# A change to a kernel

A Trainium2 kernel in raw Bass. Each change is traced through the code before it is run; then its result is given, and at the end why.

## The inputs

From the reference program:

~~~python
D_MODEL = 1024
BATCH = 1
SEQ = 512
DEPTH = 1
GRID_W = 64
CTX_LEN = 256
M_HEADS = 8
M_QK_DIM = 64
M_V_DIM = 128
M_QK = M_HEADS * M_QK_DIM
M_V = M_HEADS * M_V_DIM
M_CHUNK = 64
H_HEADS = 8
H_K_DIM = 128
H_V_DIM = 128
H_K = H_HEADS * H_K_DIM
H_V = H_HEADS * H_V_DIM
H_CHUNK = 16
FFN_HIDDEN = 2816
N_MOD = 9
EPS = 1e-6
PROJ_SIZES = (M_QK, M_QK, M_V, M_V, 2 * M_HEADS, 2 * M_HEADS,
              H_K, 2 * H_K, H_V, H_V, D_MODEL, D_MODEL)
ATTN_HEADS = 8
KV_HEADS = 2
HEAD_DIM = 64
Q_PER_KV = ATTN_HEADS // KV_HEADS
ATTN_WIDTH = ATTN_HEADS * HEAD_DIM
KV_WIDTH = KV_HEADS * HEAD_DIM
SSM_WIDTH = D_MODEL - ATTN_WIDTH
SSM_GROUP = 16
SSM_GROUPS = SSM_WIDTH // SSM_GROUP
SSM_STATE = 64
CMP_BLOCK = 32
CMP_STRIDE = 16
CMP_HIDDEN = 256
SEL_BLOCK = 64
SEL_TOPN = 16
WINDOW = 512
Q_BLOCK = 128
FORCE_SCORE = 1.0e4
ROPE_THETA = 10000.0
FFN_DIM = 2816
CONV_WIDTH = 3
NORM_EPS = 1e-6
IN_WIDTH = ATTN_WIDTH + 6 * KV_WIDTH + 3 * ATTN_HEADS + SSM_WIDTH
def setup_inputs(seed=0):
    out = dict(first_inputs(seed))
    for name, value in second_inputs(seed + 1).items():
        if name != "x":
            out[name + "_2"] = value
    return out
def setup_inputs(seed=0):
    import zlib
    import numpy as np
    out = dict(_drawn_inputs(seed))
    spreads = {}
    factors = {'lam_re_2': 200.0,
     'lam_im_2': 32.24,
     'log_step_2': 38.008,
     'b_re_2': 36.68,
     'b_im_2': 38.072,
     'c_re_2': 37.624,
     'c_im_2': 37.152}
    for name, (base, spread) in spreads.items():
        noise = np.random.default_rng([zlib.crc32(name.encode()), seed]).standard_normal(out[name].shape)
        drawn = base * np.exp(spread * noise) if base else spread * noise
        out[name] = jnp.asarray(drawn.astype(out[name].dtype))
    for name, factor in factors.items():
        out[name] = (out[name] * factor).astype(out[name].dtype)
    return out
~~~

## The kernel

This version passes the check below. Parts that the changes do not touch are left out, as marked.

~~~python
import math
from contextlib import ExitStack
import numpy as np
import concourse.bass as bass
from concourse import mybir
F32 = mybir.dt.float32
FR = mybir.dt.float32r
U8 = mybir.dt.uint8
ALU = mybir.AluOpType
ACT = mybir.ActivationFunctionType
AX = mybir.AxisListType
D = 1024
KT = 8
TL = 512
# ... lines 15 to 25 left out
VEC = [
# ... lines 27 to 33 left out
    ("b_glu", 4), ("g_attn", 4), ("g_ssm", 4), ("conv_w", 132), ("conv_b", 44),
# ... lines 35 to 122 left out
def lay_out(a):
# ... lines 124 to 186 left out
    vec = {
# ... lines 188 to 201 left out
        "b_glu": cols(f["b_glu_2"][0]), "g_attn": cols(f["attn_norm_g_2"][0]),
# ... lines 203 to 212 left out
class Signal:
    def __init__(self, sem, by=1):
        self.sem, self.by, self.n, self.value = sem, by, 0, {}
    def of(self, *event):
        self.n += self.by
        if self.value.setdefault(event, self.n) != self.n:
            raise ValueError(f"{event} happens twice")
        return self.sem, self.by
    def at(self, *event):
        return self, self.value.get(event, 0)
# ... lines 223 to 230 left out
    def wait_ge(self, signal, value):
        if self.counting:
            return
        if value <= 0:
            raise ValueError(f"no such event of {signal.value}")
        if self.met.get(id(signal), 0) < value:
            self.met[id(signal)] = value
            self.e.wait_ge(signal.sem, value)
class Ring:
    def __init__(self, bufs):
        self.bufs, self.of = list(bufs), {}
# ... lines 242 to 248 left out
        self.of[key] = i
        return self.bufs[i]
    def give(self, key, *events):
        self.free.append((self.of[key], events))
# ... lines 253 to 271 left out
def build(nc, dr, out_dram, ctx):
    signals, rings = [], []
    def sig(name, by=1):
        signals.append(Signal(ctx.enter_context(nc.semaphore(name)), by))
        return signals[-1]
    def ring(bufs):
        rings.append(Ring(bufs))
        return rings[-1]
# ... lines 280 to 283 left out
    def al(name, n, dt=F32):
        c = nc.sbuf_tensor(f"{name}{count[0]}", [128, n], dt)
        count[0] += 1
        t = c.__enter__()
        held.append(c)
        return t[:, :]
# ... lines 290 to 292 left out
    def pair(name, nk, T):
        return tuple(al(name, nk * T, FR).rearrange("p (k t) -> p k t", k=nk) for _ in range(2))
    def halves_of():
        return ring([(al("wh", 2048, FR), al("wl", 2048, FR)) for _ in range(2)])
    def rows(ap, k):
        return ap.rearrange("p (k t) -> p k t", k=k)
    WRL = al("wl", SLOT * NSLOT, FR)
# ... lines 300 to 312 left out
    def vec(n):
        o, c = VOFF[n]
        return VECS[:, o:o + c]
# ... lines 316 to 326 left out
    a1l, a1c, aml, amc, a2l, b1a, b2a = [sm(8) for _ in range(7)]
    h1l, h1c, h2l = [sm(8) for _ in range(3)]
    s5c = {n: sm(32) for n in ("ls", "ph", "fr", "fi", "mag8", "ph8")}
    lb, olb, mx, e0, e1 = [sm(16).rearrange("p (d h) -> p d h", d=2) for _ in range(5)]
# ... lines 331 to 342 left out
    CB = [al("cb", 1024) for _ in range(2)]
# ... lines 344 to 348 left out
    Q1X = [al("q", TL) for _ in range(KT)]
    al("other", KT * TL)
    Q1C = [al("q", TC) for _ in range(KT)]
# ... lines 352 to 354 left out
    f1_tmp = [al("t", 512) for _ in range(3)]
# ... lines 356 to 360 left out
    def twice(name, n):
        r = al(name + "r", n, FR)
        back_to(len(held) - 1)
        return r, al(name, n)
    X1H, X1L = al("x1h", KT * TL, FR), None
    X1L, XMF = twice("x1l", KT * TL)
    x1h, x1l, xmf = rows(X1H, KT), rows(X1L, KT), rows(XMF, KT)
    after_x1 = len(held)
    C1H, C1L = al("c1h", KT * TC, FR), al("c1l", KT * TC, FR)
    c1h, c1l = rows(C1H, KT), rows(C1L, KT)
    after_c1 = len(held)
    VB = [al("v", 6 * 256).rearrange("p (i c) -> p i c", i=6) for _ in range(2)]
    after_v = len(held)
    HGW = [al("wh", 2048, FR) for _ in range(2)]
    after_hgw = len(held)
    SB = [al("s", 512) for _ in range(2)]
    after_s = len(held)
    HD = [{n: al("hd", w) for n, w in (("q", 512), ("gs", 512), ("b0", 768), ("b1", 768), ("k0", 768), ("k1", 768))}
          for _ in range(2)]
    DD = [{n: al("dd", w) for n, w in (("qi", 512), ("kn", 768), ("S", 512), ("dc", 4))} for _ in range(2)]
    AT = [al("at", 512) for _ in range(2)]
    OS = [al("os", 512) for _ in range(2)]
    back_to(after_s)
    al("other", 4096)
    XMS = al("xms", KT * TL)
    xms = rows(XMS, KT)
    back_to(after_s)
    qt = rows(al("qt", 4 * TL), 4)
    after_qt = len(held)
    mn = [None, None] + AT
    yc = [DD[0]["kn"][:, 256 * i:256 * i + 256] for i in range(3)]
    BR = XC[:, 0:1024]
    KS = XC[:, 1024:1792]
    EB = [X[:, 1024 * i:1024 * i + 1024] for i in range(4)]
    xsave, xmsave, hhsave = [nc.dram_tensor(n, (128, 4096), F32, kind="Internal").ap() for n in ("latents", "mixed", "hgrn")]
    HN = X
    hn = rows(HN, 4)
    kw = HN[:, 0:2048].rearrange("p (d i c) -> p d i c", d=2, i=2)
    kn = rows(HN[:, 2048:3072], 2)
    VM = al("vm", 6 * 1032)
    vm = VM.rearrange("p (i h c) -> p i h c", i=6, h=8)
    kt = rows(al("kt", 4 * TL), 4)
    Mr = al("mr", 512)
    gC, wC, uC, wcC = al("gc", 256), al("wc", 256), al("uc", 256), al("wcc", 128)
    gCv, wCv, uCv = [z.rearrange("p (i r) -> p i r", i=4) for z in (gC, wC, uC)]
    wcv = wcC.rearrange("p (i r) -> p i r", i=2)
    csl = al("cs", 2 * 4 * 129).rearrange("p (d j c) -> p d j c", d=2, j=4)
    A3 = al("a", 1280)
    back_to(after_hgw)
    WG = al("wg", 1024)
    wi, gu = WG[:, 0:512], WG[:, 512:1024]
    back_to(after_c1)
    GR4 = al("gr", 4 * 768)
    G, LFs, Bq, gr = [GR4[:, 768 * i:768 * i + 768] for i in range(4)]
    back_to(after_x1)
    NBS = al("nb", 2048)
    MGW = [al("wh", 2048, FR) for _ in range(2)]
    cols4 = sm(6)
    mxc, nmc, mC = cols4[0:64, 0:1], cols4[0:64, 1:2], cols4[0:64, 2:3]
    BR2, BK = XC[:, 0:1024], XC[:, 1024:1536]
    DN = [sm(2) for _ in range(2)]
    al("other", 1024)
    HHL, HHF = twice("hhl", 8 * TL)
    HHH = al("hhh", 8 * TL, FR)
    HML, HMF = twice("hml", 8 * TL)
    HMH = al("hmh", 8 * TL, FR)
    SV2 = al("sv", 2048)
    hhl, hhf, hhh, hml, hmf, hmh = [rows(z, 8) for z in (HHL, HHF, HHH, HML, HMF, HMH)]
    sv = [z[:, 512 * i:512 * i + 512] for z in (XC, SV2) for i in range(4)]
    ssq = sm(32)
    back_to(base)
    Q2 = [[al("q", TL) for _ in range(KT)] for _ in range(2)]
    back_to(base)
    al("other", 4 * 2048)
    Q3 = [al("q", TL) for _ in range(KT)]
    back_to(base)
    f2_x = pair("xs", KT, TL)
    f2_tmp = [al("t", 512) for _ in range(4)]
    f2_hid = pair("h", max(GR2), TL)
    f2_tmp += [al("t", 512) for _ in range(2)]
    f2_half = halves_of()
    S5C = al("s5c", NCST2 - NCSTA)
    POW = al("pow", 4 * 32 * (CH + 1)).rearrange("p (s g m) -> p s g m", s=4, g=32)
    SB5 = [al("sb5", 512).rearrange("p (m g c) -> p m g c", m=4, g=8) for _ in range(2)]
    B1, B2_, BM, BT = [al("bb", 128).rearrange("p (g c) -> p g c", g=8) for _ in range(4)]
    T5 = al("t5", 4736)
    A1 = al("a1", 1024)
    KO = A1[0:16, :]
    NIL = al("nil", 512)
    tab5 = nc.dram_tensor("s5_tables", (4, 128, 4736), F32, kind="Internal").ap()
    lag5 = nc.dram_tensor("s5_lags", (16, 32, 256), F32, kind="Internal").ap()
    uh5 = nc.dram_tensor("s5_u", (4, 128, 512), F32, kind="Internal").ap()
    yh5 = nc.dram_tensor("s5_y", (4, 128, 512), F32, kind="Internal").ap()
    back_to(base)
    bn = [al("t", 512) for _ in range(3)]
    x2h = rows(al("x2h", KT * TL, FR), KT)
    back_to(len(held) - 1)
    XM2 = al("xm", KT * TL)
    C2 = al("c2", NCSTA)
    def cst2(n):
        o, c = COFF2[n]
# ... lines 462 to 468 stand in the diff
    K2R, K2 = twice("k2", 4 * TL)
    k2 = K2.rearrange("p (y h t) -> p y h t", y=2, h=2)
    vn = rows(al("vn", 4 * 280), 4)
    XK = al("xk", 2 * 2 * TL)
    xk = XK.rearrange("p (y h t) -> p y h t", y=2, h=2)
    RPR, RPF = twice("rp", 4 * TL)
    RP = [RPF[:, 512 * i:512 * i + 512] for i in range(4)]
    g1 = al("g1", 2 * 2 * 62).rearrange("p (y m c) -> p y m c", y=2, m=2)
    KC, VC = al("kc", 62), al("vc", 128)
    SCc = bn[0][:, 0:248]
    scv = SCc.rearrange("p (h n) -> p h n", h=8)
    PCT = [XM2[:, 1024:2048], XM2[:, 0:1024]]
    PB = RP
    rj = [al("rj", 1024)[:, 0:16 * 62].rearrange("p (j h n) -> p j h n", j=16, h=2) for _ in range(2)]
    back_to(len(held) - 2)
    PTR, PTA = twice("pt", 2048)
    PT = [z.rearrange("p (b h t) -> p b h t", b=8, h=2) for z in (PTA, XM2[:, 2048:4096])]
    c8 = sm(8)
    RC = [sm(8) for _ in range(2)]
    C2M = [sm(2) for _ in range(4)]
    SUM = [sm(8).rearrange("p (y h) -> p y h", y=2) for _ in range(2)]
    RS = [sm(8).rearrange("p (y h) -> p y h", y=2) for _ in range(2)]
    gv = vn[:, :, 256:280].rearrange("p i (h y) -> p i h y", y=3)
    ck2, cv2 = [vec(n).rearrange("p (k d) -> p k d", k=2) for n in ("ck2", "cv2")]
    pe = vec("pe").rearrange("p (y j) -> p y j", y=2)
    al("below", 1188)
# ... lines 495 to 507 stand in the diff
    back_to(base)
    f3_half = halves_of()
    f3_x = pair("xs", KT, TL)
    f3_tmp = [al("t", 512) for _ in range(6)]
    f3_hid = pair("h", max(GR2), TL)
    ZB = [al("z", 512) for _ in range(3)]
    UB = [al("u", 512) for _ in range(3)]
    back_to(base)
    fn = [al("t", 512) for _ in range(3)]
    XO = al("xo", KT * TL)
    xo = rows(XO, KT)
    back_to(0)
    banks = ring([p[:, :] for p in PS])
    slots = ring([WR[:, SLOT * i:SLOT * i + SLOT] for i in range(NSLOT)])
    landed = [sig(f"w{i}", 16) for i in range(NSLOT)]
    ld, xld, cld = sig("ld", 16), sig("xld", 16), sig("cld", 16)
    ldc, ldc2 = sig("ldc", 16), sig("ldc2", 16)
    setup = sig("setup")
    smallA = sig("small_act")
    m8P = sig("m8_pool")
    statA, statV, statP = sig("stat_act"), sig("stat_dve"), sig("stat_pe")
    rowP, rowA = sig("row_pe"), sig("row_act")
    mvV = sig("mv_dve")
    hiA, loV = sig("wsplit_hi"), sig("wsplit_lo")
    nuV, nhA, nlV = sig("norm_u"), sig("norm_hi"), sig("norm_lo")
    upP, dnP = sig("ffn_up"), sig("ffn_down")
    siluA, gateV, gateP = sig("ffn_silu"), sig("ffn_gate"), sig("ffn_gate_pool")
    hidA, hidP = sig("ffn_hid_hi"), sig("ffn_hid_lo")
    accV = sig("ffn_acc")
    convA, convV = sig("conv_act"), sig("conv_dve")
    cgV, cgA = sig("s5_const_dve"), sig("s5_const_act")
    def weight(key):
        i = slots.of.get((key,), 0)
        return slots.bufs[i][:, 0:key[2]], landed[i].at(key)
    def load(e, w, key, *done):
        ap = slots.take(w, key)
        e.dma_start(ap[:, 0:key[2]], dr[key[0]][key[1]][:, 0:key[2]]).then_inc(*landed[slots.of[(key,)]].of(key))
        slots.give((key,), *done)
    def sp_start(e, w):
        e.dma_start(VECS, dr["vec"]).then_inc(*ld.of("vec"))
        for u in range(2):
            load(e, w, ("ada", u, 2048), (rowP, u))
        o = COFF["rmF"][0]
        e.dma_start(CSTS[:, 0:o], dr["cst"][:, 0:o]).then_inc(*ldc.of("cst"))
        e.dma_start(X, dr["x"]).then_inc(*xld.of("x"))
        for u in range(2, 4):
            load(e, w, ("ada", u, 2048), (rowP, u))
        e.dma_start(XC, dr["ctx"]).then_inc(*cld.of("ctx"))
        for u in range(4, 8):
            load(e, w, ("ada", u, 2048), (rowP, u))
        e.dma_start(CSTS[:, o:NCST], dr["cst"][:, o:NCST]).then_inc(*ldc2.of("masks"))
        m = ("m8", 0, 896)
        ap = slots.take(w, m)
        e.dma_start(ap[:, 0:896], dr["m8"]).then_inc(*landed[slots.of[(m,)]].of(m))
        slots.give((m,), (m8P, "m8"))
    def pool_start(e, w):
        ap, there = weight(("m8", 0, 896))
        w.wait_ge(*there)
        e.tensor_copy(M8[:, :], ap).then_inc(*m8P.of("m8"))
    def logs(e):
        e.preload_act_table_set("natural_log_exp_and_others")
    def act_square(e, w, name, src, T, k, sq, gain=1.0):
        e.activation(sq[k], src[:, k, :], ACT.Square, scale=gain).then_inc(*statA.of(name, k))
    def dve_square(e, w, name, T, k, sq):
        if k:
            w.wait_ge(*statA.at(name, 0))
            w.wait_ge(*statA.at(name, k))
            if k >= 2:
                w.wait_ge(*statV.at(name, k - 1))
            e.tensor_tensor(sq[0], sq[0], sq[k], ALU.add).then_inc(*statV.of(name, k))
    def pe_squares(e, w, name, T, n_k, sq, free=None):
        b = banks.take(w, name)
        w.wait_ge(*statV.at(name, n_k - 2))
        mm(e, b[:, 0:T], ones128, sq[0], True, False)
        w.wait_ge(*statA.at(name, n_k - 1))
        mm(e, b[:, 0:T], ones128, sq[n_k - 1], False, True).then_inc(*statP.of(name))
        banks.give((name,), free or (statA, name, "ln"))
    def act_rsqrt(e, w, name, src, T, width, rs):
        e.activation(rs[:, 0:T], src[:, 0:T], ACT.Ln, scale=1.0 / width, bias=eps).then_inc(*statA.of(name, "ln"))
        w.wait_ge(*statA.at(name, "ln"))
# ... lines 588 to 597 left out
    def act_start(e, w):
# ... lines 599 to 611 left out
        logs(e)
# ... lines 613 to 636 left out
    def pe_start(e, w):
# ... lines 638 to 640 left out
        pe_squares(e, w, "x", TL, KT, Q1X)
        pe_rows(e, w, 2, 3)
        pe_squares(e, w, "c", TC, KT, Q1C)
# ... lines 644 to 779 left out
    def split_hi1(e, w, key, high):
        ap, there = weight(key)
        hi = high.take(w, key)
        w.wait_ge(*there)
        e.activation(hi[:, 0:key[2]], ap, ACT.Copy).then_inc(*hiA.of(key))
# ... lines 785 to 787 left out
    def split_lo1(e, w, key, high):
        ap, there = weight(key)
        w.wait_ge(*hiA.at(key))
        e.tensor_tensor(below(key), ap, high(key)[:, 0:key[2]].bitcast(F32), ALU.subtract).then_inc(*loV.of(key))
# ... lines 792 to 820 left out
    def act_norm3(e, w, parts, ybuf):
        for i, ((name, src, T, gain, shift, rs, hi, lo), k) in enumerate(norm_seq(parts)):
            w.wait_ge(*nuV.at(name, k))
            e.activation(hi[:, k, :], ybuf[i % 3][:, 0:T], ACT.Identity,
                         bias=shift[:, k:k + 1]).then_inc(*nhA.of(name, k))
    def ffn_calls(F):
        out, c = [], 0
        for kind, *_ in F.tiles:
# ... lines 829 to 840 left out
    def pe_then(e, w, F):
        for x, name, src, T, sq, gain, free in F.more["then"]:
            pe_squares(e, w, name, T, KT, sq, free)
# ... lines 844 to 864 left out
    def act_ffn(e, w, F):
        hh_, hl_ = F.hid
        for i, (kind, n, q, j, key) in enumerate(F.tiles):
            if 2 <= i + 1 < len(F.tiles):
                split_hi(e, w, F.tiles[i + 1][4], F.more["half"])
            if kind == "out" and n == len(F.groups) - 1:
                if q:
                    act_then(e, w, F, q - 1)
                else:
                    logs(e)
# ... lines 875 to 879 left out
            for x, (xh, xl, T) in enumerate(F.xs):
# ... lines 881 to 886 left out
                else:
                    cw, cb = F.more["conv"]
                    zb, ub = F.more["bufs"]
                    for y in range(2):
# ... lines 891 to 896 left out
                        e.activation(u, b, ACT.Identity, scale=cw[:, 2, f:f + 1],
                                     bias=cb[:, f:f + 1]).then_inc(*convA.of(j, y, "u"))
# ... lines 899 to 920 left out
        if F.more.get("mv"):
            for key in HGK[0:2]:
                split_hi1(e, w, key, hg_hi)
        act_then(e, w, F, 3)
    def dve_ffn(e, w, F):
# ... lines 926 to 933 left out
        for i, (kind, n, q, j, key) in enumerate(F.tiles):
# ... lines 935 to 961 left out
            else:
# ... lines 963 to 965 left out
                if F.more.get("mv") and n == len(F.groups) - 1 and q == 3:
                    for k2_ in HGK[0:2]:
                        split_lo1(e, w, k2_, hg_hi)
# ... lines 969 to 1057 left out
    sil1 = ring(f1_tmp)
# ... lines 1059 to 1091 left out
    hg_hi, mg_hi = ring(HGW), ring(MGW)
# ... lines 1093 to 1101 left out
    def act_mix(e, w):
# ... lines 1103 to 1106 left out
        for k in range(KT):
            src, dst = columns(xms, x1h, k)
            w.wait_ge(*nmV.at("mx", k))
            e.activation(dst, src, ACT.Identity, bias=m1(3)[:, k:k + 1]).then_inc(*pmA.of(k))
# ... lines 1111 to 1134 left out
    def hgrn_items():
        out = [("fill", 0, 0), ("split", value_key(0, 0))] + [("fill", 0, p) for p in (1, 3, 4, 6, 7, 8, 2, 5)]
        out += [("gates", 0), ("fill", 0, 9), ("split", ("whf", 1, 2048)), ("logs", 0)] + [("v", 0, i) for i in range(6)] + [("prep", 0, n) for n in range(LEAD)]
        for h in range(8):
            for i in range(14):
# ... lines 1140 to 1170 left out
                if i == 9 and h < 7:
                    out += [("gates", h + 1)] + fill
                    out += [("split", ("whf", h + 2, 2048))] if h < 6 else []
                    out.append(("logs", h + 1))
# ... lines 1175 to 1238 left out
    def pool_hgrn(e, w):
        w.wait_ge(*nlV.at("mc", KT - 1))
        w.wait_ge(*saveL.at("x"))
        for item, *a in HG:
# ... lines 1243 to 1258 left out
            elif item == "state" and a[2] == 0:
                h, j, _ = a
# ... lines 1261 to 1276 left out
    def act_hgrn(e, w):
        for item, *a in HG:
            if item == "fill":
# ... lines 1280 to 1289 left out
                bias = {"b0": vec("hb_f")[:, h:h + 1], "b1": vec("hb_f")[:, h + 8:h + 9], "q": vec("hb_q")[:, h:h + 1],
# ... lines 1291 to 1298 left out
                e.activation(z[dst][:, o:o + T], banks("fill", h, dst, which)[:, 0:T], ACT.Identity,
                             bias=bias).then_inc(*fA.of(h, dst, which))
                if p == 9:
                    w.wait_ge(*fA.at(h, "gs", "l"))
                    e.activation(SB[0], z["q"], ACT.Sigmoid).then_inc(*fA.of(h, "sq"))
                    e.activation(SB[1], z["gs"], ACT.Sigmoid).then_inc(*fA.of(h, "sg"))
                    logs(e)
            elif item == "logs":
                h, = a
                for j in range(2):
                    b = HD[h % 2][f"b{j}"]
                    e.activation(b, b, ACT.Ln, scale=olb[:, j, h:h + 1], bias=lb[:, j, h:h + 1]).then_inc(*fA.of(h, "ln", j))
            elif item == "gates":
# ... lines 1312 to 1318 left out
                for j in range(2):
                    e.activation(z[f"k{j}"], z[f"b{j}"], ACT.Sigmoid, scale=-1.0).then_inc(*fA.of(h, "k", j))
                    w.wait_ge(*fA.at(h, "k", j))
                    e.activation(z[f"b{j}"], z[f"b{j}"], ACT.Sigmoid).then_inc(*fA.of(h, "b", j))
                w.wait_ge(*fA.at(h, "b", 1))
            elif item == "split":
                split_hi1(e, w, a[0], hg_hi)
# ... lines 1326 to 1354 left out
            elif item == "out":
# ... lines 1356 to 1360 left out
                else:
                    w.wait_ge(*oP.at(h, "m"))
                    e.activation(SB[0], banks("m", h), ACT.Ln, scale=1.0 / 128, bias=eps).then_inc(*oA.of(h, "ln"))
                    w.wait_ge(*oA.at(h, "ln"))
                    e.activation(SB[0], SB[0], ACT.Exp, scale=-0.5).then_inc(*oA.of(h, "exp"))
    def dve_hgrn(e, w):
        for item, *a in HG:
# ... lines 1368 to 1375 left out
            elif item == "logs":
# ... lines 1377 to 1417 left out
            elif item == "split":
                split_lo1(e, w, a[0], hg_hi)
# ... lines 1420 to 1454 left out
                    e.tensor_copy(S[:, order[0], :], bu[:, 0:128]).then_inc(*stV.of(h, j, "S", 0))
# ... lines 1456 to 1462 left out
            elif item == "out" and a[1] == 1:
                h, _ = a
# ... lines 1465 to 1615 left out
    def act_mlstm(e, w):
        split_hi1(e, w, MLW[1], hg_hi)
# ... lines 1618 to 1622 left out
        e.activation(LFs, LFs, ACT.Ln, bias=1.0).then_inc(*gtA.of("ln"))
        logs(e)
        for j in range(2):
            R = slice(32 * j, 32 * j + 32)
            w.wait_ge(*gtV.at("neg", j))
            e.activation(gr[R, 512:768], gr[R, 512:768], ACT.Exp, bias=nmc[R]).then_inc(*gtA.of("wc", j))
            w.wait_ge(*gtV.at("M", j))
            e.activation(wi[R, :], Mr[R, :], ACT.Exp, scale=-1.0, bias=mC[R]).then_inc(*gtA.of("wi", j))
            w.wait_ge(*gtV.at("gu", j))
            e.activation(gu[R, :], gu[R, :], ACT.Exp, scale=-1.0).then_inc(*gtA.of("gu", j))
        for u in range(4):
            hg_hi.give((MLW[u],), (mlP, "v", u, 3))
            split_hi1(e, w, MLW[u + 2], hg_hi)
        for i in range(4):
            w.wait_ge(*mlP.at("k", i))
            e.activation(kt[:, i, :], banks("k", i), ACT.Identity, bias=vec("mb_k")[:, i:i + 1]).then_inc(*mlA.of("k", i))
        for u in range(2):
            hg_hi.give((MLW[4 + u],), (mlP, "kn", u, 1))
        split_hi1(e, w, MGK[0], mg_hi)
        w.wait_ge(*osL[0].at(6))
        w.wait_ge(*osL[1].at(7))
    def dve_mlstm(e, w):
        split_lo1(e, w, MLW[1], hg_hi)
# ... lines 1646 to 1682 left out
        for u in range(4):
# ... lines 1684 to 1689 left out
            split_lo1(e, w, MLW[u + 2], hg_hi)
# ... lines 1691 to 1801 left out
    def act_scan(e, w):
        w.wait_ge(*mlV.at("uC"))
        for item, n in ML:
            h, j = UNIT[n]
            col = 32 * j + h
            if item == "decay":
# ... lines 1808 to 1812 left out
                for i, (o, lo, hi) in enumerate(spans(n)):
                    p = o + 128 * i - lo
                    e.activation(a[:, p:p + 128], NM[:, 128 * i:128 * i + 128], ACT.Exp,
                                 bias=gCv[:, i, col:col + 1]).then_inc(*dcA.of(n, i, 0))
                    if hi - lo > 128:
                        r = (128 * i + 128, 512) if j == 0 else (0, 128 * i)
                        e.activation(a[:, o + r[0] - lo:o + r[1] - lo], NB[:, r[0]:r[1]], ACT.Exp,
                                     bias=gCv[:, i, col:col + 1]).then_inc(*dcA.of(n, i, 1))
# ... lines 1821 to 1841 left out
    def dve_scan(e, w):
        split_lo1(e, w, MGK[0], mg_hi)
# ... lines 1844 to 1890 left out
    def pe_scan(e, w):
        w.wait_ge(*mlV.at("C", 1, 3, 1))
        for item, n in ML[2:]:
# ... lines 1894 to 1904 left out
            elif item == "out":
                a, sp = AB[n % 3], spans(n)
                w.wait_ge(*wtV.at(n, 3))
                for hf in range(2):
                    b = banks.take(w, "i", n, hf)
                    for t in range(2):
                        T = 2 * hf + t
                        ss = list(range(0, T + 1) if j == 0 else range(T, 4))
                        for i in ss:
                            o, lo, hi = sp[i]
                            c = o - lo + 128 * T
                            m = mm(e, b[:, 129 * t:129 * t + 129], a[:, c:c + 128], vm[:, i, h, :], i == ss[0], i == ss[-1])
# ... lines 1917 to 1946 left out
    def act_merge(e, w):
        def begin(key):
            if mg_next(key):
                split_hi1(e, w, mg_next(key), mg_hi)
# ... lines 1951 to 1961 left out
        e.activation(ssq, ssq, ACT.Ln, scale=1.0 / 128, bias=eps).then_inc(*rnA.of("ln"))
        w.wait_ge(*rnA.at("ln"))
        e.activation(ssq, ssq, ACT.Exp, scale=-0.5).then_inc(*rnA.of("exp"))
        for u, key in enumerate(WO):
            if u:
                begin(key)
            for h in (2 * u, 2 * u + 1):
# ... lines 1969 to 1971 left out
                e.activation(SGB[h % 4], banks("wo", h), ACT.Sigmoid, bias=vec("mb_o")[:, h:h + 1]).then_inc(*mgA.of("o", h))
# ... lines 1973 to 1979 left out
        for m, key in enumerate(WG_):
            if m:
                begin(key)
            for j in range(2):
# ... lines 1984 to 1988 left out
                e.activation(SGB[(2 * m + j) % 4], banks("wgg", m, j), ACT.Sigmoid,
                             bias=vec(("mb_gm", "mb_gh")[j])[:, m:m + 1]).then_inc(*mgA.of("g", m, j))
# ... lines 1991 to 1995 left out
        logs(e)
# ... lines 1997 to 2009 left out
    def dve_merge(e, w):
# ... lines 2011 to 2019 left out
        split_lo1(e, w, WO[1], mg_hi)
# ... lines 2021 to 2030 left out
        for u, key in enumerate(WO):
            if u:
                split_lo1(e, w, mg_next(key), mg_hi)
# ... lines 2034 to 2037 left out
        split_lo1(e, w, mg_next(WG_[0]), mg_hi)
# ... lines 2039 to 2044 left out
        for m, key in enumerate(WG_):
            if m:
                split_lo1(e, w, mg_next(key), mg_hi)
            if mg_next(WP[m]):
                split_lo1(e, w, mg_next(WP[m]), mg_hi)
# ... lines 2050 to 2057 left out
        for u, key in enumerate(WM):
            if u < 3:
                split_lo1(e, w, mg_next(key), mg_hi)
# ... lines 2061 to 2076 left out
    def pe_merge(e, w):
        def branch(m_, y, wh, wl):
            name, xh, xl = (("hm", hmh, hml), ("hh", hhh, hhl))[y]
            b = banks.take(w, "wpp", m_, y)
# ... lines 2081 to 2083 left out
            m.then_inc(*mgP.of("p", m_, y))
            banks.give(("wpp", m_, y), (mgV, "s", m_, y))
# ... lines 2086 to 2105 left out
        for m_, key in enumerate(WG_):
            wh, wl = both_parts(w, key, mg_hi)
            for y in range(2):
                b = banks.take(w, "wgg", m_, y)
                for k in range(KT):
                    m = pe_group3(e, b, wh, wl, slice(128 * y, 128 * y + 128), x1h, x1l, k, k == 0, k == KT - 1)
                m.then_inc(*mgP.of("g", m_, y))
                banks.give(("wgg", m_, y), (mgA, "g", m_, y))
            wh, wl = both_parts(w, WP[m_], mg_hi)
            for y in (1, 0):
                branch(m_, y, wh, wl)
# ... lines 2117 to 2128 left out
        pe_squares(e, w, "n2", TL, KT, sv)
# ... lines 2130 to 2294 left out
    sil2 = ring(f2_tmp[0:3])
# ... lines 2296 to 2325 left out
    b2_parts = [("b2", xv, TL, b1a, m2(0), f2_tmp[5], x2h, x2l)]
# ... lines 2327 to 2350 left out
    def act_proj(e, w):
# ... lines 2352 to 2368 left out
        for y in range(2):
            for j in range(1, 16, 2):
                e.activation(rj[y][:, j, :, :], xk[:, y, :, 2 * j:2 * j + 481:16], ACT.Identity,
                             bias=pe[:, y, j:j + 1]).then_inc(*cpA.of("r", y, j))
# ... lines 2373 to 2447 left out
    def pe_b2(e, w):
# ... lines 2449 to 2452 left out
        def project(key, y, name, free, ready=False):
            wh, wl = parts(key)
            b = banks.take(w, "pr", *name)
            for k in range(KT):
                if ready:
                    w.wait_ge(*nlV.at("b2", k))
                m = pe_group3(e, b, wh, wl, slice(128 * y, 128 * y + 128), x2h, x2l, k, k == 0, k == KT - 1)
# ... lines 2460 to 2478 left out
        for y in range(2):
            two = [banks.take(w, "ch", y, m_) for m_ in range(2)]
            w.wait_ge(*cpV.at("r", y, 14))
            w.wait_ge(*cpA.at("r", y, 15))
            for i in range(2):
# ... lines 2484 to 2486 left out
                for m_ in range(2):
                    for j in range(8):
                        m = mm(e, two[m_][:, 0:62], wv[:, j, 128 * m_:128 * m_ + 128],
                               rj[y][:, 8 * i + j, :, :].rearrange("p h n -> p (h n)"), i + j == 0, i == 1 and j == 7)
                    m.then_inc(*cpP.of("h", y, i, m_))
            for m_ in range(2):
                banks.give(("ch", y, m_), (cpA, "g", y, m_))
        def values(half):
            wh, wl = parts(B2K[6 + half], 4)
            for i in range(4):
                b = banks.take(w, "vn", i) if half == 0 else banks("vn", i)
                t = slice(128 * i, 128 * i + 128)
                for k in range(4):
                    kk = 4 * half + k
                    mm(e, b[:, 0:280], x2h[:, kk, t], wh[:, k, :], kk == 0, False)
                    mm(e, b[:, 0:280], x2h[:, kk, t], wl[:, k, :], False, False)
# ... lines 2503 to 2566 left out
    def sp_att(e, w):
# ... lines 2568 to 2576 left out
        for jt in range(5):
            if jt < 4:
# ... lines 2579 to 2581 left out
                for t in range(CH):
                    e.dma_start(U8B[jt % 2][16 * t:16 * t + 16], chunks[t]).then_inc(*u8L[jt % 2].of(jt, t))
# ... lines 2584 to 2593 left out
                for t in range(CH):
                    e.dma_start(LAG[16 * t:16 * t + 16], lag5[:, 8 * jt:8 * jt + 8, 128 - 16 * t:256 - 16 * t]).then_inc(
# ... lines 2596 to 2605 left out
        for u in range(2):
            load(e, w, ("wglu", u, 1024), (glP, 2 * u + 1))
        for u in range(4):
            load(e, w, ("w2o", u, 2048), (glP, "o", 2 * u + 1))
    def act_att(e, w):
        logs(e)
# ... lines 2612 to 2614 left out
        for item, n, *more in B2:
# ... lines 2616 to 2627 left out
            elif item == "exps":
# ... lines 2629 to 2633 left out
                for y in range(2):
                    if n >= 2:
                        w.wait_ge(*tnP.at(n - 2, y))
                    e.activation(PB[(2 * n + y) % 4][:, 0:W], scores(n, y), ACT.Exp, scale=-1.0,
                                 bias=C2M[n % 4][:, y:y + 1],
# ... lines 2639 to 2656 left out
    def pool_att(e, w):
        WP, WQ, CA, c, s, mg = s5_table(T5B)
        for item, n, *more in B2:
            if item == "frame":
                w.wait_ge(*s5V.at(n, "f2"))
                e.tensor_tensor(W5, W5, TA, ALU.add).then_inc(*s5G.of(n, "w"))
# ... lines 2663 to 2674 left out
            elif item == "back":
# ... lines 2676 to 2680 left out
                e.tensor_tensor(XS5[:, :, 1:NC + 1], rows(W5, 8), rows(V5, 8), ALU.subtract).then_inc(*s5G.of(n, "x"))
    def dve_att(e, w):
# ... lines 2683 to 2687 left out
        for item, n, *more in B2:
# ... lines 2689 to 2745 left out
            elif item == "combine":
# ... lines 2747 to 2749 left out
                for o in range(2):
                    e.tensor_copy(mix[64 * o:64 * o + 64, 2 * kv:2 * kv + 2, 128 * i:128 * i + 128],
                                  b[:, :, o, :]).then_inc(*cbV.of(n, o))
            elif item == "frame":
# ... lines 2754 to 2760 left out
                tt(W5, bP, c, ALU.mult).then_inc(*s5V.of(n, "f1"))
# ... lines 2762 to 2764 left out
            elif item == "out5":
# ... lines 2766 to 2768 left out
                e.tensor_tensor_scan(W5, mg, W5, 0.0, ALU.mult, ALU.add).then_inc(*s5V.of(n, "scan_w"))
                w.wait_ge(*s5V.at(n, "scan_w"))
                tt(W5, W5, c, ALU.mult).then_inc(*s5V.of(n, "re"))
# ... lines 2772 to 2776 left out
    def pe_att(e, w):
# ... lines 2778 to 2780 left out
        for item, n, *more in B2:
# ... lines 2782 to 2786 left out
                        m = mm(e, b[:, 31 * h:31 * h + 31], q8[0:64, h, 128 * n:128 * n + 128],
                               KC[0:64, 31 * (h // 4):31 * (h // 4) + 31], True, True)
                    m.then_inc(*cmP.of(n, "s"))
                    banks.give(("cs", n), (cmV, n, "mask"))
                elif s == 2:
                    w.wait_ge(*cmV.at(n, "scaled"))
                    for v in range(2):
                        b = banks.take(w, "ct", n, v)
                        for h in range(4):
                            m = e.transpose(b[0:31, 128 * h:128 * h + 128], SCc[:, 31 * (4 * v + h):31 * (4 * v + h) + 31], ident)
                        m.then_inc(*cmP.of(n, "t", v))
                        banks.give(("ct", n, v), (cmA, n, "t", v))
            elif item == "scores":
                i, h, W = AU[n]
                for y in range(2):
                    if y == 0 or W > 256:
                        banks.take(w, "sc2", n, y)
                    mm(e, scores(n, y), q8[0:64, h, 128 * i:128 * i + 128], k2[0:64, y, h // 4, 0:W], True,
                       True).then_inc(*scP.of(n, y))
            elif item == "exps":
                for y in range(1 if AU[n][2] <= 256 else 2):
                    banks.give(("sc2", n, y), (exA, n, 1))
            elif item == "turned":
                i, h, W = AU[n]
                for y in range(2):
                    if y == 0 or W > 256:
                        banks.take(w, "tn", n, y)
                    p, t = PB[(2 * n + y) % 4], turned(n, y)
                    w.wait_ge(*wtG.at(n, y))
                    for c in range(0, W, 128):
                        m = e.transpose(t[:, c:c + 128], p[:, c:c + 128], ident)
                    m.then_inc(*tnP.of(n, y))
                for y in range(1 if W <= 256 else 2):
                    banks.give(("tn", n, y), (tnA, n, 1))
            elif item == "values":
                H = n // 2
                i, kv = H // 2, H % 2
                if n % 2 == 0:
                    banks.take(w, "val", H)
                c = slice(256 * (n % 2), 256 * (n % 2) + 256)
                o = banks("val", H)[0:64, c]
                w.wait_ge(*cmA.at(i, "t", kv))
                mm(e, o, VC[0:31, 64 * kv:64 * kv + 64], PCT[i % 2][0:31, 512 * kv + c.start:512 * kv + c.stop], True, False)
                w.wait_ge(*tnA.at(2 * n + 1, 1))
                w.wait_ge(*vnV.at(i, "cp"))
                for y in range(2):
                    for s in range(i + 1):
                        m = mm(e, o, vn[:, s, 128 * y + 64 * kv:128 * y + 64 * kv + 64],
                               blocks(2 * n)[:, (i + 1) * y + s, :, :].rearrange("p h t -> p (h t)"), False, y == 1 and s == i)
                m.then_inc(*vlP.of(n))
            elif item == "combine":
                banks.give(("val", n), (cbV, n, 1))
            elif item == "in":
                WP, WQ, CA, c, s, mg = s5_table(T5B)
                w.wait_ge(*inL.at(n))
                w.wait_ge(*u8L[n % 2].at(n, CH - 1))
                for name, wv in (("P", WP), ("Q", WQ)):
                    b = banks.take(w, name, n)
                    for g in range(8):
                        m = mm(e, b[:, NC * g:NC * g + NC], wv[:, g, :], U8B[n % 2][:, g, :], True, True)
                    m.then_inc(*s5P.of(n, name))
            elif item == "frame":
                banks.give(("P", n), (s5V, n, "f4"))
                banks.give(("Q", n), (s5V, n, "f3"))
            elif item == "sum":
                WP, WQ, CA, c, s, mg = s5_table(T5B)
                b = banks.take(w, "y", n)
                w.wait_ge(*ouL.at(n, CH - 1))
                w.wait_ge(*s5G.at(n, "x"))
                w.wait_ge(*s5V.at("zero"))
                for g in range(8):
                    o = b[:, NC * g:NC * g + NC]
                    mm(e, o, CA[:, g, 1:CH + 1, :].rearrange("p m c -> p (m c)"), XS5[:, g, 0:NC], True, False)
                    m = mm(e, o, LAG[:, g, :], U8B[n % 2][:, g, :], False, True)
                m.then_inc(*s5P.of(n, "Y"))
                banks.give(("y", n), (s5A, n, "Y"))
    glP, glA, glV = sig("glu_pe"), sig("glu_act"), sig("glu_dve")
    gnV, gnA, gnL = sig("ssm_norm"), sig("ssm_norm_hi"), sig("ssm_norm_lo")
    WO2 = [("w2o", u, 2048) for u in range(4)]
    endO = (glV, "x", 7)
# ... lines 2867 to 2872 stand in the diff
            e.activation(mixh[name][k], mix[:, k + (4 if name == "ss" else 0), :], ACT.Copy).then_inc(*gnA.of(name, k))
    def dve_mix_norm(e, w, name, src, gain, rs):
        w.wait_ge(*statA.at(name, "exp"))
        o = 4 if name == "ss" else 0
        for k in range(5):
            if k < 4:
                e.scalar_tensor_tensor(out=mix[:, o + k, :], in0=src[:, k, :], scalar=gain[:, k:k + 1], in1=rs, op0=ALU.mult,
                                       op1=ALU.mult).then_inc(*gnV.of(name, k))
            if k:
                w.wait_ge(*gnA.at(name, k - 1))
                e.tensor_tensor(mixl[name][k - 1], mix[:, o + k - 1, :], mixh[name][k - 1].bitcast(F32),
                                ALU.subtract).then_inc(*gnL.of(name, k - 1))
    def act_glu(e, w):
        for jt in range(4):
            w.wait_ge(*s5V.at(jt, "y"))
            e.activation(ys[:, jt, :], ys[:, jt, :], ACT.Gelu_apprx_tanh).then_inc(*glA.of("gelu", jt))
        w.wait_ge(*cbV.at(7, 1))
        for m in range(4):
# ... lines 2891 to 2914 stand in the diff
                split_hi(e, w, f3_first[1], f3_half)
    def dve_glu(e, w):
        for m in range(3):
# ... lines 2918 to 2938 stand in the diff
    def pe_glu(e, w):
        w.wait_ge(*glA.at("gelu", 3))
        for m_ in range(4):
            ap, there = weight(("wglu", m_ // 2, 1024))
            wv = rows(ap, 4)
            w.wait_ge(*there)
            b = banks.take(w, "glu", m_)
            c = 128 * (m_ % 2)
            for k in range(4):
# ... lines 2948 to 2954 stand in the diff
            b = banks("w2o", m_)
            for k in range(4):
                w.wait_ge(*gnL.at(norm, k))
                kk = k + (4 if norm == "ss" else 0)
                mm(e, b, wh[:, kk, c], mixh[norm][k], kk == 0, False)
                mm(e, b, wh[:, kk, c], mixl[norm][k], False, False)
                m = mm(e, b, wl[:, kk, c], mixh[norm][k], False, kk == KT - 1)
            if norm == "ss":
                m.then_inc(*glP.of("o", m_))
                banks.give(("w2o", m_), (glV, "x", m_))
# ... lines 2965 to 2971 stand in the diff
        for m_ in range(4, 8):
            banks.take(w, "w2o", m_)
            out(m_, "an")
            out(m_, "ss")
        pe_squares(e, w, "n3", TL, KT, SQS)
    nxV = sig("out_norm")
    out_ = sig("out", 16)
    cw = vec("conv_w").rearrange("p (y f) -> p y f", y=3)
    F3 = Ffn("f3", "f3i", "f3o", GR2, [(*f3_x, TL)], f3_hid, gate="conv", half=f3_half, conv=(cw, vec("conv_b")),
             bufs=(ring(ZB), ring(UB)), into=[(xv, m2(5))],
             norm=("n3",), then=[(0, "out", xv, TL, Q3, None, None)])
    f3_parts = [("n3", xv, TL, b2a, m2(3), f3_tmp[2], *f3_x)]
    end3 = (accV, "f3", len(GR2) - 1, 7, 0)
    def act_ffn3(e, w):
        w.wait_ge(*statP.at("n3"))
        act_rsqrt(e, w, "n3", banks("n3"), TL, D, f3_tmp[2])
        act_norm3(e, w, f3_parts, f3_tmp[3:6])
        act_ffn(e, w, F3)
        w.wait_ge(*statP.at("out"))
        act_rsqrt(e, w, "out", banks("out"), TL, D, f3_tmp[2])
    def dve_ffn3(e, w):
        w.wait_ge(*endO[0].at(*endO[1:]))
        split_lo(e, w, f3_first[1], f3_half)
        dve_norm3(e, w, f3_parts, f3_tmp[3:6])
        dve_ffn(e, w, F3)
        w.wait_ge(*end3[0].at(*end3[1:]))
        dve_norm(e, w, "out", xv, KT, vec("g_nf"), f3_tmp[2], xo, nxV)
    def pe_ffn3(e, w):
        pe_ffn(e, w, F3)
    def sp_out(e, w):
        for k in range(0, KT, 2):
            c = slice(TL * k, TL * (k + 2))
            w.wait_ge(*nxV.at("out", k + 1))
            e.dma_start(out_dram[:, c], XO[:, c]).then_inc(*out_.of(k))
        w.wait_ge(*out_.at(6))
    def sync_program(e, w):
        sp_start(e, w)
        sp_ffn(e, w, F1)
        sp_hgrn(e, w)
        sp_mlstm(e, w)
        sp_merge(e, w)
        sp_ffn(e, w, F2)
        sp_b2(e, w)
        sp_att(e, w)
        sp_ffn(e, w, F3)
        sp_out(e, w)
    def scalar_program(e, w):
        act_start(e, w)
        act_ffn1(e, w)
        act_mix(e, w)
        act_hgrn(e, w)
        act_mlstm(e, w)
        act_scan(e, w)
        act_merge(e, w)
        act_ffn2(e, w)
        act_b2(e, w)
        act_proj(e, w)
        act_att(e, w)
        act_glu(e, w)
        act_ffn3(e, w)
    def vector_program(e, w):
        dve_start(e, w)
        dve_ffn1(e, w)
        dve_mix(e, w)
        dve_hgrn(e, w)
        dve_mlstm(e, w)
        dve_scan(e, w)
        dve_merge(e, w)
        dve_ffn2(e, w)
        dve_b2(e, w)
        dve_proj(e, w)
        dve_att(e, w)
        dve_glu(e, w)
        dve_ffn3(e, w)
    def gpsimd_program(e, w):
        pool_start(e, w)
        pool_ffn(e, w, F1)
        pool_mix(e, w)
        pool_hgrn(e, w)
        pool_merge(e, w)
# ... lines 3052 to 3093 left out
~~~

## The check

Each version is built for the chip and then run in the instruction-level simulator with its race detector on. The run must end, and the outputs must be finite and agree with the reference within bounds. A version can fail by a data race, a semaphore race, a deadlock, NaN or inf, wrong values, a read of memory that it has not written, or a refusal by the build. The simulator fills memory that was never written with NaN and refuses most reads of bytes that still belong to an earlier tile. The race detector takes semaphore waits and drains, with what follows from them, as order. Queue order serves between TensorE's matmuls and transposes, except in the row-tile case below; on another engine it does not order a compute instruction's write after an earlier compute instruction's read, whatever the distance. It also counts as data races, when nothing orders them, two engines on one PSUM bank and 32-partition quadrant, reads included; two matmuls from different row tiles of one tiling mode into one bank and quadrant; and two Pool instructions in which different Q7 cores both read or both write the same 16 partitions, the cores being counted from each operand's start partition. A wait on an engine's compute instruction covers its earlier compute instructions. Most reads of SBUF or PSUM bytes last written under another tensor's name are refused, padding included.

## Change 1, to the kernel above

~~~diff
--- before.py
+++ after.py
@@ -462,7 +462,8 @@
         return C2[:, o:o + c]
     x2l = rows(al("x2l", KT * TL, FR), KT)
     back_to(len(held) - 1)
-    mix = rows(al("mix", 8 * TL), 8)
+    MXR, MX = twice("mix", 8 * TL)
+    mix = rows(MX, 8)
     USR, US = twice("us", 4 * TL)
     us = rows(US, 4)
     q8 = rows(al("q8", 8 * TL), 8)
@@ -495,13 +496,13 @@
     b2_half = halves_of()
     back_to(len(held) - 5)
     T5R, T5B = twice("cs", 4736)
-    LAG = rows(al("lag", 1024), 8)
-    U8B = [rows(al("u8", 512), 8) for _ in range(2)]
+    LUR, LU = twice("lu", 2048)
+    LAG, *U8B = [rows(LU[:, a:b], 8) for a, b in ((0, 1024), (1024, 1536), (1536, 2048))]
     W5, V5, TA, TB = [al("w5", 512) for _ in range(4)]
     XS5 = al("xs5", 8 * (NC + 1)).rearrange("p (g k) -> p g k", g=8)
     YT = TB
     ys = rows(XK, 4)
-    wo_hi = ring([T5R[:, 2048 * i:2048 * i + 2048] for i in range(2)])
+    wo_hi = ring([T5R[:, 0:2048], T5R[:, 2048:4096], LUR, MXR[:, 2048:4096]])
     mixh, mixl = [{n: [z[:, 512 * k:512 * k + 512] for k in range(4)] for n, z in (("an", a), ("ss", b))}
                   for a, b in ((USR, RPR), (K2R, PTR))]
     y2 = rows(XM2[:, 2048:4096], 4)
@@ -2867,6 +2868,10 @@
     SQS = [q8[:, k, :] for k in range(KT)]
     SQA = SQS[4:8]
     f3_first = [("f3i", j, 2048) for j in range(2)]
+    def act_gate(e, w, *tiles_):
+        for m in tiles_:
+            w.wait_ge(*glP.at(m))
+            e.activation(y2[:, m, :], banks("glu", m), ACT.Sigmoid, bias=vec("b_glu")[:, m:m + 1]).then_inc(*glA.of("sig", m))
     def act_mix_hi(e, w, name):
         for k in range(4):
             w.wait_ge(*gnV.at(name, k))
@@ -2891,24 +2896,24 @@
             act_square(e, w, "an", mix, TL, m, SQA)
         for key in WO2[0:2]:
             split_hi1(e, w, key, wo_hi)
-        for m in range(4):
-            w.wait_ge(*glP.at(m))
-            e.activation(y2[:, m, :], banks("glu", m), ACT.Sigmoid, bias=vec("b_glu")[:, m:m + 1]).then_inc(*glA.of("sig", m))
+        act_gate(e, w, 0, 1)
         logs(e)
         w.wait_ge(*statP.at("an"))
         act_rsqrt(e, w, "an", banks("an"), TL, 512, W5)
         act_mix_hi(e, w, "an")
+        act_gate(e, w, 2, 3)
+        logs(e)
         for m in range(4):
             w.wait_ge(*glV.at("y", m))
             act_square(e, w, "ss", y2, TL, m, SQS)
+        split_hi1(e, w, WO2[2], wo_hi)
         w.wait_ge(*statP.at("ss"))
         act_rsqrt(e, w, "ss", banks("ss"), TL, 512, V5)
         act_mix_hi(e, w, "ss")
+        w.wait_ge(*gnL.at("ss", 3))
+        split_hi1(e, w, WO2[3], wo_hi)
         split_hi(e, w, f3_first[0], f3_half)
         for m in range(8):
-            if m in (0, 2):
-                wo_hi.give((WO2[m // 2],), (glP, "o", m + 1))
-                split_hi1(e, w, WO2[2 + m // 2], wo_hi)
             w.wait_ge(*glV.at("x", m))
             act_square(e, w, "n3", xv, TL, m, SQS)
             if m == 5:
@@ -2918,21 +2923,21 @@
             dve_square(e, w, "an", TL, m, SQA)
         for key in WO2[0:2]:
             split_lo1(e, w, key, wo_hi)
+        dve_mix_norm(e, w, "an", mix, vec("g_attn"), W5)
         for m in range(4):
             w.wait_ge(*glA.at("sig", m))
             e.tensor_tensor(y2[:, m, :], y2[:, m, :], ys[:, m, :], ALU.mult).then_inc(*glV.of("y", m))
-        dve_mix_norm(e, w, "an", mix, vec("g_attn"), W5)
         for m in range(3):
             dve_square(e, w, "ss", TL, m, SQS)
+        split_lo1(e, w, WO2[2], wo_hi)
         dve_mix_norm(e, w, "ss", y2, vec("g_ssm"), V5)
+        split_lo1(e, w, WO2[3], wo_hi)
         split_lo(e, w, f3_first[0], f3_half)
         for m in range(8):
             if m >= 2:
                 dve_square(e, w, "n3", TL, m - 2, SQS)
             if m == 7:
                 dve_square(e, w, "n3", TL, 6, SQS)
-            if m in (2, 4):
-                split_lo1(e, w, WO2[m // 2 + 1], wo_hi)
             w.wait_ge(*glP.at("o", m))
             e.scalar_tensor_tensor(out=xv[:, m, :], in0=banks("w2o", m), scalar=m2(2)[:, m:m + 1], in1=xv[:, m, :],
                                    op0=ALU.mult, op1=ALU.add).then_inc(*glV.of("x", m))
@@ -2948,7 +2953,8 @@
                 m = mm(e, b, wv[:, k, c:c + 128], ys[:, k, :], k == 0, k == 3)
             m.then_inc(*glP.of(m_))
             banks.give(("glu", m_), (glA, "sig", m_))
-        pe_squares(e, w, "an", TL, 4, SQA)
+            if m_ == 1:
+                pe_squares(e, w, "an", TL, 4, SQA)
         def out(m_, norm):
             wh, wl = both_parts(w, WO2[m_ // 2], wo_hi)
             c = slice(128 * (m_ % 2), 128 * (m_ % 2) + 128)
@@ -2965,7 +2971,7 @@
         for m_ in range(4):
             banks.take(w, "w2o", m_)
             out(m_, "an")
-            if m_ == 0:
+            if m_ == 1:
                 pe_squares(e, w, "ss", TL, 4, SQS)
         for m_ in range(4):
             out(m_, "ss")
~~~

### Trace

1. Hunks in order.
   - `mix` becomes the F32 half of `twice("mix", 4096)`, with `MXR` the float32r tensor on the same bytes.
   - `LAG` and both `U8B` become slices of `LU`, with twin `LUR`.
   - `wo_hi` goes from two buffers to four, adding `LUR` and `MXR[:, 2048:4096]`.
   - `act_gate` is new. ACT gates 0,1, then norm "an", then gates 2,3 with a second `logs`. `split_hi1` of WO2[2] moves before "ss" rsqrt and WO2[3] after `gnL.at("ss", 3)`. The gives of WO2[0], WO2[1] go.
   - DVE runs `dve_mix_norm` "an" before the four products; the low splits move to match.
   - PE runs squares "an" after glu 1 and squares "ss" after `out(1, "an")`.

2. Space and held counts. `twice` allocates, calls `back_to(len(held) - 1)` and allocates again, so it holds one entry. `mix` stays at 4096 floats. `LU` is 2048 = 1024 + 512 + 512. Three held entries become one, but the next printed `back_to` after this block goes to `base`, so no relative count is upset in the shown lines. Nothing grows.

3. Shapes. `rows(LU[:, 0:1024], 8)` is [128, 8, 128], and `LU[:, 1024:1536]` and `LU[:, 1536:2048]` give [128, 8, 64]. `LAG[16 * t:16 * t + 16]` and `U8B[jt % 2][:, g, :]` keep their shapes. `LAG, *U8B` makes `U8B` a list of two. The matmul operands stay F32 under `LU`, the name the DMAs write. On the other side, split_hi1 writes `LUR` as FR; PE and the DVE subtraction read it through the ring. Each read follows a write under its own name.

4. Is `LU` still being read when WO2[2] is written to it? Assuming the ring hands out untouched buffers in list order (its take is left out), WO2[0..3] get T5R low, T5R high, LUR, MXR. The last readers are PE's "in" at n=3 and "sum" at n=3: `LAG[:, g, :], U8B[n % 2][:, g, :]`. ACT has passed `w.wait_ge(*glP.at(m))` for m=3 before that split, and glP 3 is a later PE instruction, so it covers them. The DMAs into LU were waited on by PE through `u8L[n % 2].at(n, CH - 1)` and `ouL.at(n, CH - 1)`. The overwrite is ordered.

5. Is `mix[:, 4:8]` still live when WO2[3] lands on it? Attention's combine writes only `2 * kv:2 * kv + 2`, blocks 0..3. Blocks 4..7 are written by DVE "ss" normalization (o=4), read by ACT `act_mix_hi`, and read by the DVE subtraction into `mixl`. ACT's own earlier reads need more than queue order. The new `w.wait_ge(*gnL.at("ss", 3))` supplies it: that subtraction waited on `gnA.at("ss", 3)`, covering ACT's four copies, and follows all DVE writes and reads of those blocks. No printed later code reads `mix` 4..7.

6. How long does the MXR half stay in use? PE reads it for out 6 and 7, "an" and "ss". The f3 region from `base` puts `f3_half` at floats 0..8191 and `f3_x` from 8192, so `f3_x` can cover mix. `act_norm3` and the normalization need `statP.at("n3")`, issued by PE after `out(7, "ss")`. Half 0, used by f3_first[0], covers `bn` and the first 2560 floats of x2h, not MXR. Half 1 reaches XM2[0:2560], including y2[0]; its high split comes at m == 5, long after y2 was read.

7. Removed gives: four buffers serve four keys, so no take must wait for a give. `both_parts(w, WO2[m_ // 2], wo_hi)` still finds each key.

8. Do weight slots deadlock? The load order is wglu 0,1, w2o 0..3, f3i 0. NSLOT is not printed. With four slots, w2o 2 needs glP 1 and w2o 3 needs glP 3, both reached before the splits. With three, w2o 2 needs glP 3, and w2o 3 needs glP ("o", 1). That needs "ss" halves and WO2[0], WO2[1], all complete before WO2[3] is split. Only two slots would close a cycle, and nothing printed indicates two.

9. Cross-engine order by hand.
   - ACT: gelu 0..3, squares an 0..3, splits 0,1, gates 0,1 (PE glu 0,1 need only gelu 3, weights and banks), then waits for statP "an".
   - PE after glu 1 needs statV an 2 and statA an 3, both available because ACT issues the squares before its gates and DVE starts with those squares.
   - ACT exp lets DVE normalize "an", which exchanges gnV/gnA with `act_mix_hi`. ACT then does gates 2,3; DVE then multiplies 0..3.
   - ACT squares ss 0..3 and splits WO2[2]; DVE adds squares and waits hiA WO2[2]. PE reaches squares "ss" after outs 0 and 1 of "an", needing gnL an and loV of WO2[0], both already issued on DVE.
   - ACT rsqrt, mix hi "ss", gnL wait, split WO2[3]. DVE does mix norm, then the low split, in the same sequence. No cycle appears.

10. Banks, taking eight. Takes run glu0, glu1, an, glu2, glu3, w2o0, w2o1, ss; then w2o2 reuses glu0's (sig 0), w2o3 glu1's (sig 1), w2o4 an's (ln), w2o5 and w2o6 glu2's and glu3's. w2o7 takes ss's bank, waiting on statA ss "ln". All are events ACT reaches without needing that take. Each old reader is waited for, so no bank is shared by two engines.

11. Scratch reuse. "an" squares use q8[4..7], "ss" q8[0..3]. n3 squares wait on glV x m, hence glP o m, which follows both PE squares. W5 is written by rsqrt after statP "an", with s5V ("y", 3) waited; V5 later still. With "an" now beside glu 2,3, USR and K2R are written while PE reads XK and wglu slots: different memory. The PB transposes in RPF precede statP an in PE order.

12. Signal numbering. glA runs gelu 0..3, sig 0..3; glV runs y then x; hiA and loV both run WO2 0..3, then f3i 0. No event is issued twice and each counter has one engine. Sigmoid is followed by `logs` before each Ln, so the right table set is reached.

13. Forecast: no fault is found. The riskiest access is WO2[3]'s high part over mix blocks 4..7, closed by `w.wait_ge(*gnL.at("ss", 3))`. The residual doubt is the unseen slot count and ring take. The version should pass.

Verdict before the run: it passes the check (chance of passing: 90 in 100).

### Result

The version passed the check. It also gave the right result on a Trainium2 chip.

## Why change 1 passed

A near version failed with a data race:

~~~text
RaceCondition: Single-core race (core 0)
WRITE(wh192) without proper synchronization with prior op READ(x2h157) which is DVE instruction #2040, but this WRITE is only synchronized with DVE instructions through #2039.
Prior Instruction I-7455 : DVE TensorTensor wait:S[wsplit_hi]>=140 out=[dt.float32r@wl0_set+2048:[[8192, 128], [1, 2048]]] in=[dt.float32@w1_set+2048:[[8192, 128], [1, 2048]], dt.float32@x2h157_set:[[4096, 128], [1, 2048]]] op=AluOpType.subtract  update:S[wsplit_lo]++1
[cut]
~~~

From that version to this one:

~~~diff
--- before.py
+++ after.py
@@ -454,6 +454,5 @@
     back_to(base)
     bn = [al("t", 512) for _ in range(3)]
-    X2HF = al("x2h", KT * TL, FR)
-    x2h = rows(X2HF, KT)
+    x2h = rows(al("x2h", KT * TL, FR), KT)
     back_to(len(held) - 1)
     XM2 = al("xm", KT * TL)
@@ -464,5 +463,6 @@
     x2l = rows(al("x2l", KT * TL, FR), KT)
     back_to(len(held) - 1)
-    mix = rows(al("mix", 8 * TL), 8)
+    MXR, MX = twice("mix", 8 * TL)
+    mix = rows(MX, 8)
     USR, US = twice("us", 4 * TL)
     us = rows(US, 4)
@@ -503,5 +503,5 @@
     YT = TB
     ys = rows(XK, 4)
-    wo_hi = ring([T5R[:, 0:2048], T5R[:, 2048:4096], LUR, X2HF[:, 0:2048]])
+    wo_hi = ring([T5R[:, 0:2048], T5R[:, 2048:4096], LUR, MXR[:, 2048:4096]])
     mixh, mixl = [{n: [z[:, 512 * k:512 * k + 512] for k in range(4)] for n, z in (("an", a), ("ss", b))}
                   for a, b in ((USR, RPR), (K2R, PTR))]
@@ -2911,4 +2911,5 @@
         act_rsqrt(e, w, "ss", banks("ss"), TL, 512, V5)
         act_mix_hi(e, w, "ss")
+        w.wait_ge(*gnL.at("ss", 3))
         split_hi1(e, w, WO2[3], wo_hi)
         split_hi(e, w, f3_first[0], f3_half)
~~~

The tightest spot is the fourth `wo_hi` buffer, since the high half of WO2[3] needs bytes nobody else uses until its readers finish.

The near version put it in `X2HF[:, 0:2048]`, floats 1536 to 3583 from `base`. `f3_half`'s first high buffer is floats 0 to 2047, so the two share 512. DVE #2040 reads the first 2048 of the 4096 columns of x2h157 in the `wsplit_hi`/`wsplit_lo` subtraction, the low split of WO2[3]. The write to wh192 is likely ACT's split of `f3_first[0]`, issued right after WO2[3]'s and never waiting on that subtraction. Its order through #2039 likely comes through the weight load and PE's `gnL` waits. `gnL.at("ss", 3)` precedes #2040 and alone would not have cured this.

`MXR[:, 2048:4096]` starts at 7680 plus C2's width from `base`, clear of half 0. That choice brings its own hazard: those bytes are `mix` blocks 4 to 7, which DVE reads in `gnL`'s subtractions. `w.wait_ge(*gnL.at("ss", 3))` orders them before the write. Dropping only that wait is not run.

The deciding rule, from the check's text and the message: another engine's write needs a wait covering the earlier read.

The trace in hindsight. Steps 5 and 6 decided it: the wait before the write to `mix` 4 to 7, and half 0 lying clear of MXR.

Step 6 is false in "Half 1 reaches XM2[0:2560], including y2[0]". Half 1 spans floats 4096 to 8191 and XM2 starts at 1536, so it reaches XM2[2560:4096]; y2[0], at 3584 to 4095, lies in half 0's low buffer. That write is still ordered: DVE's `split_lo` likely waits for ACT's high split, which follows `gnL` "ss" 3.

Steps 4, 8 and 10 rested on the left-out ring take, the unprinted slot count and an assumed eight banks. The pass settles for this build that neither slots nor banks close a cycle.

To carry over. When a staging buffer moves onto reused bytes, compute its float range against every later region's buffers, and check that each later writer waits for the buffer's last reader, not merely for an instruction just before it.
